# A change to a kernel

A Trainium2 kernel in raw Bass. Each change is traced through the code before it is run; then its result is given, and at the end why.

## The inputs

From the reference program:

~~~python
D_MODEL = 1024
BATCH = 1
SEQ = 128
DEPTH = 2
DEC_BATCH = 1
DEC_SEQ = 256
PAST_LEN = 128
GRID_W = 64
HEAD_DIM = 64
N_HEADS_NA = 8
WIN_ROWS = 8
WIN_COLS = 16
N_HEADS_SWA = 4
N_KV_SWA = 2
SWA_RADIUS = 128
SWA_BLOCK = 128
N_HEADS_RET = 4
RET_CHUNK = 128
CTX_Q_BLOCK = 128
WIDTH_NA = N_HEADS_NA * HEAD_DIM
WIDTH_SWA = N_HEADS_SWA * HEAD_DIM
WIDTH_KV_SWA = N_KV_SWA * HEAD_DIM
WIDTH_RET = N_HEADS_RET * HEAD_DIM
IN_SPLITS = (WIDTH_NA, WIDTH_NA, WIDTH_NA, WIDTH_SWA, WIDTH_KV_SWA, WIDTH_KV_SWA,
             WIDTH_RET, WIDTH_RET, WIDTH_RET, WIDTH_RET, D_MODEL, D_MODEL, D_MODEL)
IN_COLS = sum(IN_SPLITS)
N_GROUPS = 4
EXPERTS_PER_GROUP = 4
N_EXPERTS = N_GROUPS * EXPERTS_PER_GROUP
TOP_K_EXPERT = 2
D_EXPERT = D_MODEL // 4
ROPE_BASE = 10000.0
EPS = 1e-6
kernel_name = "hybrid_dit_natten_swa_retention_hmoe_step"
F32 = jnp.float32
~~~

The reference program's inputs, by name, type and shape:

~~~text
x_prompt: float32 [1, 128, 1024]
x_sample: float32 [1, 256, 1024]
c: float32 [1, 1024]
cache_na_k: float32 [1, 2, 8, 128, 64]
cache_na_v: float32 [1, 2, 8, 128, 64]
cache_swa_k: float32 [1, 2, 2, 128, 64]
cache_swa_v: float32 [1, 2, 2, 128, 64]
state_ret: float32 [1, 2, 2, 4, 64, 64]
c_ctx: float32 [1024]
ada_w: float32 [2, 1024, 6144]
ada_b: float32 [2, 6144]
norm1_g: float32 [2, 1024]
norm2_g: float32 [2, 1024]
w_in: float32 [2, 1024, 6144]
na_rpb: float32 [2, 8, 15, 31]
swa_sink: float32 [2, 4]
ret_decay: float32 [2, 2, 4]
ret_norm_g: float32 [2, 256]
w_br_na: float32 [2, 512, 1024]
w_br_swa: float32 [2, 256, 1024]
w_br_ret: float32 [2, 256, 1024]
w_out: float32 [2, 1024, 1024]
router_group_w: float32 [2, 1024, 4]
router_group_b: float32 [2, 4]
router_expert_w: float32 [2, 1024, 16]
router_expert_b: float32 [2, 16]
w_gate: float32 [2, 16, 1024, 256]
w_up: float32 [2, 16, 1024, 256]
w_down: float32 [2, 16, 256, 1024]
final_norm_g: float32 [1024]
~~~

## The kernel

This version passes the check below. Parts that the changes do not touch are left out, as marked.

~~~python
from contextlib import ExitStack
import numpy as np
import concourse.bass as bass
from concourse import mybir
F32 = mybir.dt.float32
F32R = mybir.dt.float32r
U32 = mybir.dt.uint32
I32 = mybir.dt.int32
ALU = mybir.AluOpType
ACT = mybir.ActivationFunctionType
AX_X = mybir.AxisListType.X
P = 128
D = 1024
DEPTH = 2
TILES = 3
TOK = TILES * P
KT = D // P
GRID_W = 64
HD = 64
# ... lines 20 to 24 left out
N_EXP, N_GRP, D_EXP = 16, 4, 256
IN_COLS = 6144
EPS = 1e-6
NEG = -1e30
CAP = 96
EXTRA = 7
ALL_BLOCKS = N_EXP + EXTRA
BLOCKS = -(-ALL_BLOCKS * CAP // P)
QA, KA, VA, QS, KS, VS, QR, KR, VR, GR = 0, 512, 1024, 1536, 1792, 1920, 2048, 2304, 2560, 2816
Z_COLS = 3072
CH = 256
SLOTS = 4
Z_CHUNKS = Z_COLS // CH
# ... lines 38 to 62 left out
EXPERT_SLOTS = SLOTS + 4
# ... lines 64 to 85 left out
C_IDENT, C_COS, C_SIN = 0, 128, 192
# ... lines 87 to 91 left out
C_BEFORE = 1108
C_ONE = 1236
C_BLOCK = 1237
C_GROUP = 1253
# ... lines 96 to 98 left out
C_END = 1412
# ... lines 100 to 140 left out
def build(nc, a, out):
    ctx = ExitStack()
    with ctx:
        def sb(name, shape, dtype=F32):
            return ctx.enter_context(nc.sbuf_tensor(name, shape, dtype))
        def sem(name):
            return ctx.enter_context(nc.semaphore(name))
        x = sb("x", [P, TILES, D])
        h_hi = sb("h_hi", [P, KT, TOK], F32R)
# ... lines 150 to 152 left out
        arena = sb("arena", [P, 60 * 256])
        hT = arena[:, 0:KT * TOK].rearrange("p (k n) -> p k n", k=KT)
        zt = arena[:, 0:TILES * Z_COLS].rearrange("p (t c) -> p t c", t=TILES)
        def gate_tile(f):
            if f < 3:
                at = (1, 2, 0)[f] * Z_COLS + KA
            elif f < 18:
                at = 9216 + (0, 1, 4, 5, 2, 3, 6, 7, 8, 9, 10, 11, 12, 13, 14)[f - 3] * TOK
            elif f < 21:
                at = (f - 18) * Z_COLS + KA + TOK
            else:
                at = (f - 21) * Z_COLS + KR
# ... lines 165 to 168 left out
        ret_g = arena[:, 14976:15232]
        bias_turned = arena[:, 11904:11904 + HEADS_NA * 384].rearrange("p (h c) -> p h c", c=384)
        xg = arena[0:CAP, 0:4096].rearrange("p (b c) -> p b c", b=4)
        yb = arena[0:CAP, 4096:8192].rearrange("p (b c) -> p b c", b=4)
# ... lines 173 to 179 stand in the diff
        r16 = arena[:, 4328:4520].rearrange("p (n t e) -> p n t e", n=4, t=TILES)
        lo = arena[:, 4520:4580].rearrange("p (t c) -> p t c", t=TILES)
        rmod = arena[:, 4608:4656].rearrange("p (t e) -> p t e", e=16)
        hot_rmod = arena[:, 4656:4752].rearrange("p (k t e) -> p k t e", k=2, e=16)
        lane = arena[:, 4752:4758].rearrange("p (k t) -> p k t", k=2)
# ... lines 185 to 191 stand in the diff
        yg = arena[:, 0:6144].rearrange("p (k t c) -> p k t c", k=2, t=TILES)
        ring = sb("ring", [P, SLOTS, KT, CH])
        def slot_tile(slot):
# ... lines 195 to 197 left out
            at = arena[:, 10496 + 2048 * n:10496 + 2048 * (n + 1)] if n < 2 else biasT[:, 2048 * (n - 2):2048 * (n - 1)]
# ... lines 199 to 207 left out
        xn = work[:, 0:3072].rearrange("p (t c) -> p t c", t=TILES)
# ... lines 209 to 219 left out
        cst = sb("cst", [P, C_END])
# ... lines 221 to 233 left out
        shift = sb("shift", [P, 2, KT, 2])
        scale = sb("scale", [P, 2, KT, 2])
        ssq = sb("ssq", [P, 2 * TILES])
        msq = sb("msq", [P, TILES])
        rstd = sb("rstd", [P, TILES])
        ssq12 = sb("ssq12", [P, 12])
        msq12 = sb("msq12", [P, 12])
        rstd12 = sb("rstd12", [P, 12])
        mhalf = sb("mhalf", [P, 12])
        zero1 = sb("zero1", [P, 1])
        rw = sb("rw", [P, KT, 20])
        rb = sb("rb", [P, 20])
# ... lines 246 to 266 left out
        token_i = ctx.enter_context(nc.sbuf_tensor("token_i", [P, ALL_BLOCKS], U32))
        extra_i = ctx.enter_context(nc.sbuf_tensor("extra_i", [1, EXTRA + 2], I32))
        fing = biasT[:, 0:D]
        ps = ctx.enter_context(nc.psum_tensor("ps", [P, 8, 512], F32))
        ident = cst[:, C_IDENT:C_IDENT + P]
# ... lines 272 to 289 left out
        mod_ready = sem("mod_ready")
        gb_psum, GB = sem("gb_psum"), 8
        gb_ready = sem("gb_ready")
        x_ready, XR = sem("x_ready"), 6
        out_tile = sem("out_tile")
        x_half = sem("x_half")
# ... lines 296 to 305 stand in the diff
        whi_ready, wlo_ready = sem("whi_ready"), sem("wlo_ready")
# ... lines 307 to 342 left out
        ret_ssq = sem("ret_ssq")
        rsq_ready = sem("rsq_ready")
# ... lines 345 to 352 left out
        zT_part = sem("zT_part")
# ... lines 354 to 360 stand in the diff
        hot_ready = sem("hot_ready")
        rank_psum = sem("rank_psum")
# ... lines 363 to 367 left out
        tokens_ready = sem("tokens_ready")
# ... lines 369 to 400 left out
        SCALED = (0, 1, 2, 3, 8, 9, 13, 14)
# ... lines 402 to 408 left out
        MODS = [(0, 0), (0, 1), (0, 3), (0, 4), (1, 0), (1, 1), (1, 3), (1, 4)]
# ... lines 410 to 415 stand in the diff
        def gate_weights(w, q):
            return w[:, q % 2].rearrange("p k c -> p (k c)").rearrange("p (k n) -> p k n", n=P)
        def hi_quarter(eng, l, seg, c, q):
# ... lines 419 to 422 left out
            if q == 1:
                before = (seg, l, c - 1) if c else {"z": ("out", l - 1, 3), "g": ("z", l, Z_CHUNKS - 1),
# ... lines 425 to 429 left out
            if seg in ("g", "br"):
                j, k0 = q // 2, 4 * (q % 2)
# ... lines 432 to 434 left out
        def lo_quarter(eng, l, seg, c, q):
            n = SPLIT[seg] + c
            eng.wait_ge(whi_ready, l * QUARTERS + (4 * n + q + 1))
            if seg in ("g", "br"):
                j, k0 = q // 2, 4 * (q % 2)
# ... lines 440 to 519 left out
        def _(pe):
# ... lines 521 to 548 left out
            def broadcast_attn_gate(l, n):
                pe.wait_ge(ada_row, ADA_ROW[l, 2] + 1)
                if n:
                    pe.wait_ge(gb_ready, l * GB + n)
                at = row_of(l, 2) + n % 2 * 512
                pe.matmul(ps[:, 7, :], cst[:, C_GROUP + n // 2:C_GROUP + n // 2 + 1].to_broadcast([P, P]),
                          mrow[:, at:at + 512], start=True, stop=True).then_inc(gb_psum, 1)
# ... lines 556 to 572 stand in the diff
            pe.wait_ge(cst_loaded, 16)
            pe.wait_ge(gains_loaded, 16 * 4 * DEPTH)
            pe.transpose(ps[:, 7, 0:96], gain_rows, cst[0:96, C_IDENT:C_IDENT + 96]).then_inc(cols_psum, 1)
            ada_chunk(0, 1, 0)
            ada_chunk(0, 1, 1)
# ... lines 578 to 591 stand in the diff
                        pe.wait_ge(small_loaded, l * SMALL_L + SMALL_L)
                        pe.wait_ge(mod_ready, MODS.index((l, 3)) + 1)
                    for n, bank in enumerate(BIAS_BANK):
# ... lines 595 to 841 left out
                for s in range(4):
                    for q in range(4):
# ... lines 844 to 847 left out
                        for t in range(TILES):
                            for n, (zx, wx) in enumerate(((h_hi, w_hi), (h_hi, w_lo), (h_lo, w_hi))):
                                mm = pe.matmul(ps[:, 3 * (s // 2) + t, :], zx[:, k, t * P:(t + 1) * P],
                                               wx[:, q % 2].rearrange("p k c -> p (k c)"),
                                               start=(k == 0 and n == 0), stop=(k == KT - 1 and n == 2))
# ... lines 853 to 893 stand in the diff
                                          cst[0:CAP, C_IDENT:C_IDENT + CAP])
# ... lines 895 to 964 left out
        def _(dve):
            count = [0]
            def link(ins):
                count[0] += 1
                ins.then_inc(dve_chain, 1)
            def linked():
                dve.wait_ge(dve_chain, count[0])
            def bcast(ap, shape, axis):
                return ap.unsqueeze(axis).to_broadcast(shape)
# ... lines 974 to 1011 left out
            for l in range(DEPTH):
                def done(item):
                    dve.wait_ge(chunk_done, SEQ[item] + 1)
                def ada_rows(ll, sec, half):
                    done(("ada", ll, sec, 2 * half + 1))
                    at = row_of(ll, sec) + half * 512
                    dve.tensor_copy(mrow[:, at:at + 512], ps[:, ada_bank(ll, sec, half), :]).then_inc(ada_row, 1)
                def attn_gate_rows(n):
                    dve.wait_ge(adab_loaded, l * 64 + 32)
                    dve.wait_ge(gb_psum, l * GB + n + 1 + 1)
                    row = gb[:, n // 2, n % 2 * 512:(n % 2 + 1) * 512]
                    dve.tensor_tensor(row, row, ps[:, 7, :], ALU.add).then_inc(gb_ready, 1)
                def moe_gate_rows():
                    dve.wait_ge(adab_loaded, l * 64 + 64)
# ... lines 1026 to 1032 stand in the diff
                def modulation(ll, sec):
                    m = MODS.index((ll, sec))
                    dve.wait_ge(mod_psum, m + 1)
                    v = ps[:, 7, 0:256].rearrange("p (b j r) -> p j b r", b=2, r=32)[:, :, :, 0:2]
                    which = sec // 3
                    bias = bcast(modb[:, ll, sec - sec // 3, :].rearrange("p (j b) -> p j b", b=2), [P, 4, 2, 2], 3)
                    if sec % 3 == 0:
                        dve.tensor_tensor(shift[:, which].rearrange("p (j b) c -> p j b c", b=2), v, bias, ALU.add).then_inc(mod_ready, 1)
                        return
                    link(dve.tensor_tensor(scale[:, which].rearrange("p (j b) c -> p j b c", b=2), v, bias, ALU.add))
                    linked()
                    dve.scalar_tensor_tensor(out=scale[:, which], in0=scale[:, which], scalar=1.0,
# ... lines 1045 to 1052 stand in the diff
                        mod_row_copy(0, 0)
                        modulation(0, 0)
                        ada_rows(0, 1, 1)
                        mod_row_copy(0, 1)
                        modulation(0, 1)
                    if which == 0:
# ... lines 1059 to 1071 stand in the diff
                    dve.wait_ge(split_hi, l * 4 + r + 1)
                    dve.tensor_tensor(h_lo[:, 2 * r:2 * r + 2, :], hT[:, 2 * r:2 * r + 2, :],
                                      h_hi[:, 2 * r:2 * r + 2, :].bitcast(F32), ALU.subtract).then_inc(split_lo, 1)
# ... lines 1075 to 1088 left out
                def rotated():
                    dve.wait_ge(zt_act, l * ZD + 3)
                    for n, (odd, tab) in enumerate(((0, C_COS), (1, C_SIN), (0, C_SIN), (1, C_COS))):
                        src = zt[:, 1:3, QS + odd:QS + 384:2].rearrange("p t (h i) -> p t h i", i=32)
# ... lines 1093 to 1340 left out
                def x_update(s):
# ... lines 1342 to 1345 left out
                    at = s % 2 * CH
# ... lines 1347 to 1353 left out
                def x_tile(t):
# ... lines 1355 to 1360 left out
                    dve.wait_ge(out_read, l * 5 + 2 + t + 1)
                    dve.scalar_tensor_tensor(out=x[:, t, 512:D], in0=tmp, scalar=0.5, in1=x[:, t, 512:D],
                                             op0=ALU.mult, op1=ALU.add).then_inc(x_ready, 1)
                for s in range(4):
                    for q in range(4):
                        if s or q >= 2:
                            lo_quarter(dve, l, "out", s, q)
                        if s == 2 and q % 2 == 1:
# ... lines 1369 to 1375 stand in the diff
                iota4 = cst[:, C_IOTA:C_IOTA + 4]
                def one_hot(values, n, iota, maximum, tmp, idx, out_hot):
                    link(dve.tensor_reduce(maximum, values, AX_X, ALU.max))
# ... lines 1379 to 1384 left out
                    link(dve.tensor_reduce(idx, tmp, AX_X, ALU.min))
# ... lines 1386 to 1396 stand in the diff
                dve.tensor_tensor(r4[:, 2], g, bcast(r1[:, 0, :], [P, TILES, 4], 2), ALU.subtract).then_inc(router_sub, 1)
                e4 = lo[:, :, 4:20].rearrange("p t (g e) -> p t g e", e=4)
                em = r16[:, 0]
# ... lines 1400 to 1403 left out
                link(dve.tensor_tensor(em.rearrange("p t (g e) -> p t g e", e=4), em.rearrange("p t (g e) -> p t g e", e=4),
                                       bcast(r4[:, 0], [P, TILES, 4, 4], 3), ALU.add))
                linked()
                one_hot(em, 16, iota16, r1[:, 2, :], r16[:, 1], r1[:, 1, :], r16[:, 2])
# ... lines 1408 to 1414 stand in the diff
                linked()
# ... lines 1416 to 1420 left out
                link(dve.reciprocal(r1[:, 6, :], r1[:, 5, :]))
# ... lines 1422 to 1467 stand in the diff
                link(dve.tensor_tensor(first, slot_f[:, :, :], lane, ALU.subtract))
                linked()
                tokens6 = [P, 2 * TILES, ALL_BLOCKS]
                link(dve.tensor_tensor(at_block[:, :, 1], bcast(cst[:, C_BLOCKS:C_BLOCKS + ALL_BLOCKS], tokens6, 1),
                                       bcast(first.rearrange("p k t -> p (k t)"), tokens6, 2), ALU.is_equal))
                dve.tensor_tensor(at_lane.rearrange("p k t n -> p (k t) n"), bcast(cst[:, C_LANE:C_LANE + CAP], [P, 2 * TILES, CAP], 1),
                                  bcast(lane.rearrange("p k t -> p (k t)"), [P, 2 * TILES, CAP], 2), ALU.is_equal).then_inc(places_ready, 1)
# ... lines 1475 to 1487 left out
                link(dve.tensor_copy(extra_i[0:1, 0:1], ends[0:1, 15:16]))
                link(dve.tensor_copy(extra_i[0:1, 1:1 + EXTRA], ownerf[0:1, :]))
# ... lines 1490 to 1498 stand in the diff
                linked()
                def block_gate(b):
                    return dve.scalar_tensor_tensor(out=slot_gate[:, b % 2], in0=gb[0:CAP, 0, :], scalar=slot_ctx[:, b:b + 1],
# ... lines 1502 to 1575 left out
                for t in range(TILES):
                    dve.wait_ge(yg_loaded[t], l * 32 + 32)
                    link(dve.tensor_tensor(yg[:, 0, t], yg[:, 0, t], yg[:, 1, t], ALU.add))
# ... lines 1579 to 1587 stand in the diff
        def _(act):
            act.dma_start(x[:, 0, :], a["x_prompt"][0]).then_inc(x_loaded, 16)
            act.dma_start(x[:, 1:3, :], a["x_sample"][0].rearrange("(t p) d -> p t d", p=P)).then_inc(x_loaded, 16)
            for ll in range(DEPTH):
                at = 48 * ll
                for n, name in enumerate(("norm1_g", "norm2_g")):
                    act.dma_start(gain_rows[at + 8 * n:at + 8 * n + 8, :], a[name][ll].rearrange("(k p) -> k p", p=P)).then_inc(gains_loaded, 16)
# ... lines 1595 to 1607 left out
            def decay(step):
# ... lines 1609 to 1611 left out
                for h in range(h0, h0 + 2):
                    n = ll * 8 + h
                    act.activation(dec[:, ll, h, :], once[:, 256:384], ACT.Exp,
                                   scale=lg[:, n:n + 1]).then_inc(act_init, 1)
                    act.activation(back[:, ll * 4 + h, :], once[:, 384:512], ACT.Exp,
                                   scale=lg[:, n + 4:n + 5]).then_inc(act_init, 1)
            act.wait_ge(x_loaded, 32)
            def squares(ready, by_tile=False):
                for t in range(TILES):
                    act.wait_ge(x_ready, ready - (TILES - 1 - t if by_tile else 0))
# ... lines 1622 to 1644 stand in the diff
                for c in range(Z_CHUNKS):
# ... lines 1646 to 1741 left out
                for t in range(TILES):
                    squares_of_half(0, t).then_inc(ssq_step, 1)
                for t in range(TILES):
                    act.wait_ge(x_ready, l * XR + 2 + t)
                    squares_of_half(1, t).then_inc(ssq_ready, 1)
                norm(1)
# ... lines 1748 to 1754 stand in the diff
                act.activation(r1[:, 4, :], r1[:, 4, :], ACT.Exp).then_inc(router_exp, 1)
                def inputs_copied(e):
# ... lines 1757 to 1759 left out
                    act.activation(hgT[:, e % 2, 0:4, :].rearrange("p k n -> p (k n)"), ps[:, 0, 0:4 * CAP],
                                   ACT.Copy).then_inc(hg_act, 1)
# ... lines 1762 to 1797 left out
                with act.If(extra > 0):
                    act.wait_ge(y_stored[0], l * Y_STORES[0] + Y_STORES[0])
                    with act.Fori(0, EXTRA) as n:
                        row = act.snap(n * CAP + N_EXP * CAP)
                        act.wait_ge(ov_g, l * EXTRA + n + 1)
                        act.activation(act_t[:, 0], ps[:, 2, 0:2 * CAP], ACT.Tanh, scale=0.5).then_inc(ov_t, 1)
                        act.wait_ge(ov_ye, l * EXTRA + n + 1)
                        act.dma_start(a["ys"][bass.ds(row, CAP)], yb[:, 0, :]).then_inc(ov_ys, 16)
# ... lines 1806 to 1808 left out
                    act.sem_inc(ov_ys, 16 * EXTRA)
# ... lines 1810 to 1820 stand in the diff
                loads = [
                    (rw[:, :, 0:4], a["router_group_w"][row].rearrange("a (k p) c -> p (a k) c", p=P)),
                    (rw[:, :, 4:20], a["router_expert_w"][row].rearrange("a (k p) c -> p (a k) c", p=P)),
# ... lines 1824 to 1839 left out
                for rp in range(2):
                    for h in range(HEADS_NA):
# ... lines 1842 to 1844 left out
                        src = bass.AP(tensor=a["na_rpb_flat"].tensor, offset=off,
                                      ap=[[1, GRID_W], [RPB_W, 6], [1, GRID_W]])
                        pool.dma_start(bias_turned[rp * GRID_W:(rp + 1) * GRID_W, h, :].rearrange("p (s c) -> p s c", s=6),
                                     src).then_inc(small_loaded, 16)
            for l in range(DEPTH):
                def gate_bias(section):
                    for c in range(2):
                        pool.dma_start(gb[:, c, :], a["ada_b"][bass.ds(l, 1), section * D:(section + 1) * D].to_broadcast([P, D])
                                       ).then_inc(adab_loaded, 16)
# ... lines 1854 to 1860 stand in the diff
                pool.wait_ge(init_dve, 14)
# ... lines 1862 to 1871 left out
                if l == 0:
                    fill = BLOCKS - N_EXP * CAP // P
                    pool.dma_start(a["ys"][N_EXP * CAP:BLOCKS * P].rearrange("(b p) d -> p b d", p=P),
                                   x[:, 0:1, :].to_broadcast([P, fill, D])).then_inc(filled, 16)
# ... lines 1876 to 1889 stand in the diff
                pool.wait_ge(filled, 16)
                pool.wait_ge(tokens_ready, l + 1)
                pool.wait_ge(xs_stored, l * 16 + 16)
                def load_block(b):
                    pool.indirect_dma_start(xg[:, b % 4, :], None, a["xs"],
                                            bass.IndirectOffsetOnAxis(ap=token_i[0:CAP, b:b + 1], axis=0)).then_inc(xg_loaded[b % 4], 16)
# ... lines 1896 to 1924 left out
                for t in range(TILES):
                    for k in range(2):
# ... lines 1927 to 1933 stand in the diff
            pool.dma_start(out["y_sample"][0].rearrange("(t p) d -> p t d", p=P), xn[:, 1:3, :]).then_inc(stored, 16)
            pool.wait_ge(kv_stored, DEPTH * KV_L)
            pool.wait_ge(state_stored, DEPTH * 16)
# ... lines 1937 to 1952 left out
    for name, shape in _OUTS.items():
# ... lines 1954 to 1959 left out
~~~

## The check

Each version is built for the chip and then run in the instruction-level simulator with its race detector on. The run must end, and the outputs must be finite and agree with the reference within bounds. A version can fail by a data race, a semaphore race, a deadlock, NaN or inf, wrong values, a read of memory that it has not written, or a refusal by the build. The simulator fills memory that was never written with NaN and refuses most reads of bytes that still belong to an earlier tile. The race detector takes semaphore waits and drains, with what follows from them, as order. Queue order serves between TensorE's matmuls and transposes, except in the row-tile case below; on another engine it does not order a compute instruction's write after an earlier compute instruction's read, whatever the distance. It also counts as data races, when nothing orders them, two engines on one PSUM bank and 32-partition quadrant, reads included; two matmuls from different row tiles of one tiling mode into one bank and quadrant; and two Pool instructions in which different Q7 cores both read or both write the same 16 partitions, the cores being counted from each operand's start partition. A wait on an engine's compute instruction covers its earlier compute instructions. Most reads of SBUF or PSUM bytes last written under another tensor's name are refused, padding included.

## Change 1, to the kernel above

~~~diff
--- before.py
+++ after.py
@@ -173,7 +173,7 @@
         hgT = arena[:, 8192:8192+16*CAP].rearrange("p (b k n) -> p b k n", b=2, k=KT)
         act_t = arena[:, 9728:9728+4*CAP].rearrange("p (b c) -> p b c", b=2)
         aT = arena[:, 10112:10112+4*CAP].rearrange("p (b c) -> p b c", b=2)
-        hotsum = arena[:, 4096:4144].rearrange("p (t e) -> p t e", e=16)
+        hotsum = arena[:, 6144:6144 + 144].rearrange("p (t e) -> p t e", e=16)
         e16 = arena[:, 4144:4208].rearrange("p (n e) -> p n e", e=16)
         owner = arena[:, 4208:4208 + 16 * EXTRA].rearrange("p (n e) -> p n e", e=16)
         ownerf = arena[:, 4320:4320 + EXTRA]
@@ -185,7 +185,6 @@
         first = arena[:, 4758:4764].rearrange("p (k t) -> p k t", k=2)
         at_lane = arena[:, 4768:4768 + 6 * CAP].rearrange("p (k t n) -> p k t n", k=2, t=TILES)
         at_block = arena[:, 5536:5536 + 12 * ALL_BLOCKS].rearrange("p (kt v n) -> p kt v n", v=2, n=ALL_BLOCKS)
-        loT = arena[0:20, 6144:6144 + TOK]
         slot_w = arena[0:CAP, 14656:14656 + ALL_BLOCKS]
         slot_ctx = arena[0:CAP, 14688:14688 + ALL_BLOCKS]
         spare = arena[0:1, 14592:14592 + 4 * EXTRA]
@@ -296,10 +295,9 @@
         ssq_ready, SSQ = sem("ssq_ready"), 6
         ssq_step = sem("ssq_step")
         pool_step = sem("pool_step")
-        POOL_L = 3
-        rstd_ready, RS = sem("rstd_ready"), 2
+        rstd_ready, RS = sem("rstd_ready"), 4
         xn_ready, XN = sem("xn_ready"), 6
-        xT_psum, XT = sem("xT_psum"), 16
+        xT_psum, XT = sem("xT_psum"), 32
         hT_dve, HT = sem("hT_dve"), 16
         hT_act = sem("hT_act")
         split_hi, split_lo = sem("split_hi"), sem("split_lo")
@@ -354,7 +352,6 @@
         zT_ready = sem("zT_ready")
         z_hi, z_lo = sem("z_hi"), sem("z_lo")
         out_read = sem("out_read")
-        loT_psum, loT_ready = sem("loT_psum"), sem("loT_ready")
         lo_psum = sem("lo_psum")
         h2_psum = sem("h2_psum")
         h2_ready = sem("h2_ready")
@@ -410,6 +407,27 @@
         MROW = {0: 0, 1: 0, 2: 0, 3: 1, 4: 0, 5: 1}
         def ada_bank(l, sec, half):
             return 5 + half if l == 0 and sec < 2 else 6
+        def turned(l, which, k, c):
+            if (l, which) == (0, 0):
+                return 2 * k + 2
+            return l * XT + 16 * which + KT * c + (k | (1 if c else 3)) + 1
+        def normed(l, which, k, c):
+            if (l, which) == (0, 0):
+                return (hT_act if k % 2 else hT_dve), 2 * (k // 2) + c + 1
+            if c == 0:
+                return (hT_act if k // 4 else hT_dve), l * HT + 8 * which + k % 4 + 1
+            return (hT_act if k // 2 % 2 else hT_dve), l * HT + 8 * which + 4 + 2 * (k // 4) + k % 2 + 1
+        def tile_turned(k, t):
+            if t == 0:
+                return ps[:, k // 4, (k % 4) * P:(k % 4 + 1) * P]
+            at = k % 2 * 256 + (t - 1) * P
+            return ps[:, 2 + k // 2, at:at + P]
+        def part_turned(l, which, k, c):
+            if (l, which) == (0, 0):
+                return ps[:, k, P * c:(P, TOK)[c]]
+            if c == 0:
+                return tile_turned(k, 0)
+            return ps[:, 2 + k // 2, k % 2 * 256:k % 2 * 256 + 256]
         def row_of(l, sec):
             return D if (l, sec) == (0, 1) else D * MROW[sec]
         SPLIT = {"z": 0, "g": Z_CHUNKS, "br": Z_CHUNKS + G_CHUNKS, "out": Z_CHUNKS + G_CHUNKS + 4}
@@ -556,17 +574,28 @@
             def broadcast_moe_gate(l):
                 for cnd in range(2):
                     for half in range(2):
-                        pe.matmul(ps[:, 4 + 2 * cnd + half, :], cst[:, C_GROUP + cnd:C_GROUP + cnd + 1].to_broadcast([P, P]),
+                        pe.matmul(ps[:, 2 * cnd + half, :], cst[:, C_GROUP + cnd:C_GROUP + cnd + 1].to_broadcast([P, P]),
                                   mrow[:, row_of(l, 5) + half * 512:row_of(l, 5) + (half + 1) * 512],
                                   start=True, stop=True).then_inc(gb_psum, 1)
-            def norm_transposes(l, which, k0, k1):
-                pe.wait_ge(xn_ready, l * XN + 3 * which + 3)
+            def first_transposes(k0, k1):
+                pe.wait_ge(xn_ready, 3)
                 for k in range(k0, k1):
                     if k == KT - 1:
-                        pe.wait_ge(mod_ready, MODS.index((l, 3 * which + 1)) + 1)
+                        pe.wait_ge(mod_ready, MODS.index((0, 1)) + 1)
                     for t in range(TILES):
                         mm = pe.transpose(ps[:, k, t * P:(t + 1) * P], xn[:, t, k * P:(k + 1) * P], ident)
-                    mm.then_inc(xT_psum, 1)
+                        if t != 1:
+                            mm.then_inc(xT_psum, 1)
+            def norm_transposes(l, which):
+                pe.wait_ge(mod_ready, MODS.index((l, 3 * which + 1)) + 1)
+                for t in range(TILES):
+                    pe.wait_ge(xn_ready, l * XN + 3 * which + t + 1)
+                    if which:
+                        pe.wait_ge(out_read, l * 5 + (5 if t else 2))
+                    for k in range(KT):
+                        mm = pe.transpose(tile_turned(k, t), xn[:, t, k * P:(k + 1) * P], ident)
+                        if t != 1:
+                            mm.then_inc(xT_psum, 1)
             pe.wait_ge(init_dve, 3)
             for c in range(4):
                 ada_chunk(0, 0, c)
@@ -578,14 +607,17 @@
             pe.wait_ge(cols_ready, 1)
             pe.wait_ge(group_ready, 1)
             mod_sums(0, 0)
-            norm_transposes(0, 0, 0, 5)
+            first_transposes(0, 5)
             ada_chunk(0, 1, 2)
             mod_columns(0, 0)
             ada_chunk(0, 1, 3)
             mod_sums(0, 1)
             mod_columns(0, 1)
             for l in range(DEPTH):
-                norm_transposes(l, 0, 0 if l else 5, KT)
+                if l:
+                    norm_transposes(l, 0)
+                else:
+                    first_transposes(5, KT)
                 def bias_rows_turned(part):
                     if part == 0:
                         pe.wait_ge(zt_dve, l * ZD + ZD + 1)
@@ -853,41 +885,36 @@
                             if s == 3 and q == 3 and t < TILES - 1:
                                 mm.then_inc(out_tile, 1)
                         mm.then_inc(quarter_done if q < 3 else chunk_done, 1)
-                pe.wait_ge(out_read, l * 5 + 5)
-                norm_transposes(l, 1, 0, KT)
+                norm_transposes(l, 1)
+                pe.wait_ge(*normed(l, 1, 3, 0))
+                pe.wait_ge(*normed(l, 1, 7, 0))
                 for k in range(KT):
-                    pe.wait_ge(hT_act if k % 2 else hT_dve, l * HT + 8 + 2 * (k // 2 + 1))
-                    mm = pe.matmul(ps[0:20, 0, 0:TOK], rw[:, k, :], hT[:, k, :], start=(k == 0), stop=(k == KT - 1))
-                mm.then_inc(loT_psum, 1)
+                    pe.matmul(ps[:, 6, 0:20], hT[:, k, 0:P], rw[:, k, :], start=(k == 0), stop=(k == KT - 1))
+                for k in range(KT):
+                    pe.wait_ge(*normed(l, 1, k, 1))
+                    for t in (1, 2):
+                        mm = pe.matmul(ps[:, 5 + t, 20:40], hT[:, k, t * P:(t + 1) * P], rw[:, k, :],
+                                       start=(k == 0), stop=(k == KT - 1))
+                mm.then_inc(lo_psum, 1)
                 for t in range(TILES):
                     for k in range(KT):
-                        mm = pe.transpose(ps[:, 2 + 2 * t + k // 4, (k % 4) * P:(k % 4 + 1) * P], hT[:, k, t * P:(t + 1) * P], ident)
+                        mm = pe.transpose(ps[:, 2 * t + k // 4, (k % 4) * P:(k % 4 + 1) * P], hT[:, k, t * P:(t + 1) * P], ident)
                     mm.then_inc(h2_psum, 1)
-                    if t == 0:
-                        pe.wait_ge(loT_ready, l + 1)
-                        for tt in range(TILES):
-                            mm = pe.transpose(ps[:, 1, tt * 20:(tt + 1) * 20], loT[:, tt * P:(tt + 1) * P],
-                                              cst[0:20, C_IDENT:C_IDENT + 20])
-                        mm.then_inc(lo_psum, 1)
                 ones = cst[:, C_ONE:C_ONE + 1].to_broadcast([P, P])
-                pe.wait_ge(hot_ready, l * 1 + 1)
-                for t in range(TILES):
-                    for before in range(t):
-                        pe.matmul(ps[:, 0, 64 + 16 * t:80 + 16 * t], ones, hotsum[:, before, :], start=(before == 0), stop=False)
-                    pe.matmul(ps[:, 0, 64 + 16 * t:80 + 16 * t], cst[:, C_BEFORE:C_BEFORE + P], hotsum[:, t, :],
-                              start=(t == 0), stop=True)
-                for t in range(TILES):
-                    mm = pe.matmul(ps[:, 0, 112:128], ones, hotsum[:, t, :], start=(t == 0), stop=(t == TILES - 1))
-                mm.then_inc(rank_psum, 1)
+                pe.wait_ge(hot_ready, l * 2 + 1)
+                pe.matmul(ps[:, 6, 64:128], cst[:, C_BEFORE:C_BEFORE + P], hotsum[:, 0:4, :].rearrange("p t e -> p (t e)"),
+                          start=True, stop=False)
+                pe.wait_ge(hot_ready, l * 2 + 2)
+                pe.matmul(ps[:, 6, 80:128], ones, hotsum[:, 0:9:4, :], start=False, stop=True).then_inc(rank_psum, 1)
                 pe.wait_ge(h2_ready, l * TILES + TILES)
+                broadcast_moe_gate(l)
                 pe.wait_ge(places_ready, l * 2 + 2)
                 for k in range(2):
                     for t in range(TILES):
-                        mm = pe.matmul(ps[0:CAP, 0, 128:128 + 2 * ALL_BLOCKS], at_lane[:, k, t, :],
+                        mm = pe.matmul(ps[0:CAP, 6, 128:128 + 2 * ALL_BLOCKS], at_lane[:, k, t, :],
                                        at_block[:, k * TILES + t].rearrange("p v n -> p (v n)"),
                                        start=(k == 0 and t == 0), stop=(k == 1 and t == TILES - 1))
                 mm.then_inc(token_psum, 1)
-                broadcast_moe_gate(l)
                 def expert_inputs(src):
                     for k in range(KT):
                         mm = pe.transpose(ps[:, k // 4, (k % 4) * CAP:(k % 4 + 1) * CAP], src[:, k * P:(k + 1) * P],
@@ -1026,7 +1053,7 @@
                     for n in range(4):
                         dve.wait_ge(gb_psum, l * GB + 4 + n + 1 + 1)
                         row = gb[:, n // 2, (n % 2) * 512:(n % 2 + 1) * 512]
-                        dve.tensor_tensor(row, row, ps[:, 4 + n, :], ALU.add).then_inc(gb_ready, 1)
+                        dve.tensor_tensor(row, row, ps[:, n, :], ALU.add).then_inc(gb_ready, 1)
                 def mod_row_copy(ll, sec):
                     dve.wait_ge(mod_sum, MODS.index((ll, sec)) + 1)
                     dve.tensor_copy(mod_rows, ps[:, 7, 0:256]).then_inc(mod_rows_ready, 1)
@@ -1045,8 +1072,8 @@
                                              in1=bcast(gain[:, ll, which, :], [P, KT, 2], 2),
                                              op0=ALU.add, op1=ALU.mult).then_inc(mod_ready, 1)
                 def norm(which):
-                    dve.wait_ge(rstd_ready, l * RS + which + 1)
                     for t in range(TILES):
+                        dve.wait_ge(rstd_ready, l * RS + 2 * which + (2 if t == TILES - 1 else 1))
                         dve.tensor_scalar(xn[:, t, :], x[:, t, :], rstd[:, t:t + 1], None, ALU.mult).then_inc(xn_ready, 1)
                     if l == 0 and which == 0:
                         ada_rows(0, 1, 0)
@@ -1059,13 +1086,25 @@
                         for q in range(2):
                             lo_quarter(dve, l, "z", 0, q)
                     dve.wait_ge(mod_ready, MODS.index((l, 3 * which + 1)) + 1)
-                    for k in range(0, KT, 2):
-                        dve.wait_ge(xT_psum, l * XT + 8 * which + k + 1)
-                        for c, (n0, n1) in enumerate(((0, P), (P, TOK))):
-                            dve.tensor_scalar(hT[:, k, n0:n1], ps[:, k, n0:n1], scale[:, which, k, c:c + 1], shift[:, which, k, c:c + 1],
-                                              ALU.mult, ALU.add).then_inc(hT_dve, 1)
-                        if which == 0 and k:
-                            low_part(k // 2 - 1)
+                    def piece(k, c):
+                        n0, n1 = ((0, P), (P, TOK))[c]
+                        dve.wait_ge(xT_psum, turned(l, which, k, c))
+                        dve.tensor_scalar(hT[:, k, n0:n1], part_turned(l, which, k, c), scale[:, which, k, c:c + 1], shift[:, which, k, c:c + 1],
+                                          ALU.mult, ALU.add).then_inc(hT_dve, 1)
+                    if l or which:
+                        for k in range(4):
+                            piece(k, 0)
+                        for k in (0, 1, 4, 5):
+                            piece(k, 1)
+                        if which == 0:
+                            for r in range(3):
+                                low_part(r)
+                    else:
+                        for k in range(0, KT, 2):
+                            piece(k, 0)
+                            piece(k, 1)
+                            if k:
+                                low_part(k // 2 - 1)
                     if which == 0:
                         low_part(3)
                 def low_part(r):
@@ -1369,7 +1408,6 @@
                             x_update(q // 2)
                 for t in range(TILES):
                     x_tile(t)
-                dve.wait_ge(x_ready, l * XR + 4)
                 dve.wait_ge(x_half, l * 2 + 2)
                 norm(1)
                 iota16 = cst[:, C_IOTA:C_IOTA + 16]
@@ -1386,11 +1424,11 @@
                     linked()
                     link(dve.tensor_tensor(out_hot, tmp, bcast(idx, [P, TILES, n], 2), ALU.is_equal))
                     linked()
-                dve.wait_ge(loT_psum, l + 1)
-                dve.tensor_copy(loT, ps[0:20, 0, 0:TOK]).then_inc(loT_ready, 1)
+                link(dve.memset(hotsum[:, 3, :], 0.0))
                 dve.wait_ge(lo_psum, l * 1 + 1)
-                link(dve.tensor_tensor(lo[:, :, :], ps[:, 1, 0:60].rearrange("p (t c) -> p t c", t=TILES),
-                                       bcast(rb[:, :], [P, TILES, 20], 1), ALU.add))
+                link(dve.tensor_tensor(lo[:, 0:2, :], ps[:, 6, 0:40].rearrange("p (t c) -> p t c", t=2),
+                                       bcast(rb[:, :], [P, 2, 20], 1), ALU.add))
+                link(dve.tensor_tensor(lo[:, 2, :], ps[:, 7, 20:40], rb[:, :], ALU.add))
                 linked()
                 g = lo[:, :, 0:4]
                 one_hot(g, 4, iota4, r1[:, 0, :], r4[:, 0], r1[:, 1, :], r4[:, 1])
@@ -1408,7 +1446,11 @@
                 link(dve.scalar_tensor_tensor(out=em, in0=r16[:, 2], scalar=2 * NEG, in1=em, op0=ALU.mult, op1=ALU.add))
                 linked()
                 one_hot(em, 16, iota16, r1[:, 3, :], r16[:, 1], r1[:, 1, :], r16[:, 3])
-                dve.tensor_tensor(hotsum[:, :, :], r16[:, 2], r16[:, 3], ALU.add).then_inc(hot_ready, 1)
+                dve.tensor_tensor(hotsum[:, 0:TILES, :], r16[:, 2], r16[:, 3], ALU.add).then_inc(hot_ready, 1)
+                dve.wait_ge(hot_ready, l * 2 + 1)
+                link(dve.tensor_tensor(hotsum[:, 4, :], hotsum[:, 0, :], hotsum[:, 1, :], ALU.add))
+                linked()
+                dve.tensor_tensor(hotsum[:, 8, :], hotsum[:, 4, :], hotsum[:, 2, :], ALU.add).then_inc(hot_ready, 1)
                 dve.tensor_tensor(r1[:, 4, :], r1[:, 3, :], r1[:, 2, :], ALU.subtract).then_inc(router_sub, 1)
                 dve.wait_ge(router_exp, l * 2 + 1)
                 link(dve.tensor_reduce(r1[:, 5, :], r4[:, 2], AX_X, ALU.add))
@@ -1422,46 +1464,43 @@
                 linked()
                 link(dve.tensor_tensor(r1[:, 7, :], r1[:, 6, :], r1[:, 4, :], ALU.mult))
                 dve.wait_ge(rank_psum, l * 1 + 1)
-                rank = ps[:, 0, 64:112].rearrange("p (t e) -> p t e", t=TILES)
-                counts = ps[:, 0, 112:128]
+                rank = ps[:, 6, 64:112].rearrange("p (t e) -> p t e", t=TILES)
+                counts = ps[:, 6, 112:128]
+                hots = r16[:, 2:4]
                 link(dve.tensor_scalar(e16[:, 0, :], counts, CAP + 0.5, None, ALU.is_gt))
+                link(dve.tensor_scalar(rmod, rank, CAP - 0.5, None, ALU.is_gt))
                 for n in (2, 3):
                     linked()
                     link(dve.scalar_tensor_tensor(out=e16[:, 0, :], in0=counts, scalar=n * CAP + 0.5, in1=e16[:, 0, :],
                                                   op0=ALU.is_gt, op1=ALU.add))
-                linked()
-                link(dve.tensor_copy(e16[:, 1, :], e16[:, 0, :]))
+                    link(dve.scalar_tensor_tensor(out=rmod, in0=rank, scalar=n * CAP - 0.5, in1=rmod, op0=ALU.is_gt, op1=ALU.add))
                 for n, shift_by in enumerate((1, 2, 4, 8)):
                     linked()
-                    src, dst = e16[:, 1 + n % 2, :], e16[:, 2 - n % 2, :]
+                    src, dst = e16[:, (0, 2, 1, 2)[n], :], e16[:, 2 - n % 2, :]
                     link(dve.tensor_tensor(dst[:, shift_by:16], src[:, shift_by:16], src[:, 0:16 - shift_by], ALU.add))
                     link(dve.tensor_copy(dst[:, 0:shift_by], src[:, 0:shift_by]))
+                    if n == 0:
+                        link(dve.scalar_tensor_tensor(out=rmod, in0=rmod, scalar=-float(CAP), in1=rank, op0=ALU.mult, op1=ALU.add))
+                    if n == 1:
+                        link(dve.tensor_tensor(hot_rmod, hots, bcast(rmod, [P, 2, TILES, 16], 1), ALU.mult))
+                    if n == 2:
+                        link(dve.tensor_reduce(lane, hot_rmod, AX_X, ALU.add))
+                    if n == 3:
+                        link(dve.tensor_tensor(r16[:, 0], rank, bcast(cst[:, C_BLOCK:C_BLOCK + 16], [P, TILES, 16], 1), ALU.add))
                 linked()
                 ends = e16[:, 1, :]
-                link(dve.tensor_tensor(e16[:, 3, :], ends, e16[:, 0, :], ALU.subtract))
-                linked()
-                link(dve.tensor_scalar(e16[:, 3, :], e16[:, 3, :], float(N_EXP - 1), float(CAP), ALU.add, ALU.mult))
-                linked()
-                link(dve.tensor_tensor(e16[:, 3, :], e16[:, 3, :], cst[:, C_BLOCK:C_BLOCK + 16], ALU.subtract))
-                link(dve.tensor_tensor(r16[:, 0], rank, bcast(cst[:, C_BLOCK:C_BLOCK + 16], [P, TILES, 16], 1), ALU.add))
+                link(dve.scalar_tensor_tensor(out=e16[:, 3, :], in0=ends, scalar=float(N_EXP - 1), in1=e16[:, 0, :],
+                                              op0=ALU.add, op1=ALU.subtract))
+                linked()
+                link(dve.scalar_tensor_tensor(out=e16[:, 3, :], in0=e16[:, 3, :], scalar=float(CAP), in1=cst[:, C_BLOCK:C_BLOCK + 16],
+                                              op0=ALU.mult, op1=ALU.subtract))
                 linked()
                 link(dve.scalar_tensor_tensor(out=r16[:, 1], in0=rank, scalar=CAP - 0.5, in1=bcast(e16[:, 3, :], [P, TILES, 16], 1),
                                               op0=ALU.is_gt, op1=ALU.mult))
                 linked()
                 link(dve.tensor_tensor(r16[:, 0], r16[:, 0], r16[:, 1], ALU.add))
                 linked()
-                link(dve.tensor_scalar(rmod, rank, CAP - 0.5, None, ALU.is_gt))
-                for n in (2, 3):
-                    linked()
-                    link(dve.scalar_tensor_tensor(out=rmod, in0=rank, scalar=n * CAP - 0.5, in1=rmod, op0=ALU.is_gt, op1=ALU.add))
-                linked()
-                link(dve.scalar_tensor_tensor(out=rmod, in0=rmod, scalar=-float(CAP), in1=rank, op0=ALU.mult, op1=ALU.add))
-                linked()
-                hots = r16[:, 2:4]
-                link(dve.tensor_tensor(hot_rmod, hots, bcast(rmod, [P, 2, TILES, 16], 1), ALU.mult))
-                linked()
                 link(dve.tensor_tensor(hots, hots, bcast(r16[:, 0], [P, 2, TILES, 16], 1), ALU.mult))
-                link(dve.tensor_reduce(lane, hot_rmod, AX_X, ALU.add))
                 linked()
                 link(dve.tensor_reduce(slot_f[:, :, :], hots, AX_X, ALU.add))
                 linked()
@@ -1490,9 +1529,9 @@
                 linked()
                 dve.tensor_copy(extra_i[0:1, 1 + EXTRA:2 + EXTRA], ends[0:1, 15:16]).then_inc(routed, 1)
                 dve.wait_ge(token_psum, l + 1)
-                dve.tensor_copy(token_i[0:CAP, :], ps[0:CAP, 0, 128:128 + ALL_BLOCKS]).then_inc(tokens_ready, 1)
-                link(dve.tensor_copy(slot_w, ps[0:CAP, 0, 128 + ALL_BLOCKS:128 + 2 * ALL_BLOCKS]))
-                link(dve.tensor_scalar(slot_ctx, ps[0:CAP, 0, 128:128 + ALL_BLOCKS], P - 0.5, None, ALU.is_lt))
+                dve.tensor_copy(token_i[0:CAP, :], ps[0:CAP, 6, 128:128 + ALL_BLOCKS]).then_inc(tokens_ready, 1)
+                link(dve.tensor_copy(slot_w, ps[0:CAP, 6, 128 + ALL_BLOCKS:128 + 2 * ALL_BLOCKS]))
+                link(dve.tensor_scalar(slot_ctx, ps[0:CAP, 6, 128:128 + ALL_BLOCKS], P - 0.5, None, ALU.is_lt))
                 moe_gate_rows()
                 dve.wait_ge(gb_ready, l * GB + GB)
                 link(dve.tensor_tensor(gb[:, 0, :], gb[:, 0, :], gb[:, 1, :], ALU.subtract))
@@ -1579,9 +1618,9 @@
                     linked()
                     dve.tensor_tensor(x[:, t, :], x[:, t, :], yg[:, 0, t], ALU.add).then_inc(x_ready, 1)
                 dve.wait_ge(x_ready, l * XR + XR + 1)
-            dve.wait_ge(rstd_ready, DEPTH * RS + 1)
             dve.wait_ge(stored, 16)
             for t in range(TILES):
+                dve.wait_ge(rstd_ready, DEPTH * RS + (2 if t == TILES - 1 else 1))
                 dve.scalar_tensor_tensor(out=xn[:, t, :], in0=x[:, t, :], scalar=rstd[:, t:t + 1], in1=fing,
                                          op0=ALU.mult, op1=ALU.mult).then_inc(fin_ready, 1)
         @block.scalar
@@ -1622,23 +1661,38 @@
                     act.activation(xn[:, t, :], x[:, t, :], ACT.Square, accum_out=ssq[:, t:t + 1]).then_inc(ssq_ready, 1)
             def squares_of_half(half, t):
                 at = slice(half * 512, (half + 1) * 512)
-                return act.activation(xn[:, t, at], x[:, t, at], ACT.Square, accum_out=ssq[:, half * TILES + t:half * TILES + t + 1])
+                return act.activation(xn[:, t, at], x[:, t, at], ACT.Square, scale=D ** -0.5, accum_out=ssq[:, half * TILES + t:half * TILES + t + 1])
             for l in range(DEPTH):
                 def done(item):
                     act.wait_ge(chunk_done, SEQ[item] + 1)
                 squares(l * XR + 1, l > 0)
                 def norm(which):
                     act.wait_ge(mod_ready, MODS.index((l, 3 * which + 1)) + 1)
-                    for k in range(1, KT, 2):
-                        act.wait_ge(xT_psum, l * XT + 8 * which + k + 1)
-                        for c, (n0, n1) in enumerate(((0, P), (P, TOK))):
-                            act.activation(hT[:, k, n0:n1], ps[:, k, n0:n1], ACT.Identity, scale=scale[:, which, k, c:c + 1],
-                                           bias=shift[:, which, k, c:c + 1]).then_inc(hT_act, 1)
+                    def piece(k, c):
+                        n0, n1 = ((0, P), (P, TOK))[c]
+                        act.wait_ge(xT_psum, turned(l, which, k, c))
+                        act.activation(hT[:, k, n0:n1], part_turned(l, which, k, c), ACT.Identity, scale=scale[:, which, k, c:c + 1],
+                                       bias=shift[:, which, k, c:c + 1]).then_inc(hT_act, 1)
+                    def high_part(r):
+                        act.wait_ge(*normed(l, 0, 2 * r, 1))
+                        act.wait_ge(*normed(l, 0, 2 * r + 1, 1))
+                        act.activation(h_hi[:, 2 * r:2 * r + 2, :], hT[:, 2 * r:2 * r + 2, :], ACT.Copy).then_inc(split_hi, 1)
+                    if l or which:
+                        for k in range(4, KT):
+                            piece(k, 0)
+                        for half in range(2):
+                            for k in (4 * half + 2, 4 * half + 3):
+                                piece(k, 1)
+                            if which == 0:
+                                high_part(half)
                         if which == 0:
-                            r = k // 2
-                            act.wait_ge(hT_dve, l * HT + 2 * r + 2)
-                            act.wait_ge(hT_act, l * HT + 2 * r + 2)
-                            act.activation(h_hi[:, 2 * r:2 * r + 2, :], hT[:, 2 * r:2 * r + 2, :], ACT.Copy).then_inc(split_hi, 1)
+                            high_part(2)
+                            high_part(3)
+                    else:
+                        for k in range(1, KT, 2):
+                            piece(k, 0)
+                            piece(k, 1)
+                            high_part(k // 2)
                 for q in range(2):
                     hi_quarter(act, l, "z", 0, q)
                 norm(0)
@@ -1748,7 +1802,7 @@
                 for t in range(TILES):
                     act.wait_ge(h2_psum, l * TILES + t + 1)
                     act.activation(xn[:, t, :].rearrange("p (k h q) -> p k h q", k=KT, h=2),
-                                   ps[:, 2 + 2 * t:4 + 2 * t, :].rearrange("p h (q k) -> p k h q", k=KT), ACT.Copy).then_inc(h2_ready, 1)
+                                   ps[:, 2 * t:2 * t + 2, :].rearrange("p h (q k) -> p k h q", k=KT), ACT.Copy).then_inc(h2_ready, 1)
                 act.wait_ge(router_sub, l * 2 + 1)
                 act.activation(r4[:, 2], r4[:, 2], ACT.Exp).then_inc(router_exp, 1)
                 act.wait_ge(router_sub, l * 2 + 2)
@@ -1810,11 +1864,18 @@
             squares(DEPTH * XR + 1, True)
         @block.gpsimd
         def _(pool):
-            def root(n, ready, src, mid, dst, width, mean, signal):
+            steps = [0]
+            def step(ins):
+                steps[0] += 1
+                ins.then_inc(pool_step, 1)
+                pool.wait_ge(pool_step, steps[0])
+            def root(ready, src, mid, dst, mean, signal):
                 pool.wait_ge(*ready)
-                pool.tensor_scalar(mid[:, :], src[:, 0:width], 1.0 / mean, EPS, ALU.mult, ALU.add).then_inc(pool_step, 1)
-                pool.wait_ge(pool_step, n)
-                pool.tensor_tensor(dst[:, :], mid[:, :], mhalf[:, 0:width], ALU.pow).then_inc(signal, 1)
+                step(pool.tensor_scalar(mid, src, 1.0 / mean, EPS, ALU.mult, ALU.add))
+                pool.tensor_tensor(dst, mid, mhalf[:, 0:dst.shape[-1]], ALU.pow).then_inc(signal, 1)
+            def norm_roots(ready):
+                for t0, t1 in ((0, TILES - 1), (TILES - 1, TILES)):
+                    root((ssq_ready, ready + t1), ssq[:, t0:t1], msq[:, t0:t1], rstd[:, t0:t1], D, rstd_ready)
             pool.wait_ge(init_dve, 1)
             def small(l):
                 row = bass.ds(l, 1)
@@ -1854,7 +1915,7 @@
                 pool.wait_ge(x_ready, l * XR + 1)
                 pool.memset(biasT[:, 0:HEADS_NA * BIAS_W].rearrange("p (h c) -> p h c", c=BIAS_W)[:, :, 0:P], 0.0).then_inc(bias_ready, 1)
                 pool.memset(biasT[:, HEADS_NA * BIAS_W:], 0.0).then_inc(bias_ready, 1)
-                root(l * POOL_L + 1, (ssq_ready, l * SSQ + 3), ssq, msq, rstd, 3, D, rstd_ready)
+                norm_roots(l * SSQ)
                 pool.wait_ge(chunk_done, SEQ["z", l, 1] + 1)
                 gate_bias(2)
                 small(l)
@@ -1876,14 +1937,16 @@
                 pool.wait_ge(state_ready, l * 10 + 2)
                 pool.dma_start(out["new_state"][0][bass.ds(l, 1)].rearrange("a r h d e -> (a r h d) e").rearrange("(n p) e -> p n e", p=P),
                                state_out[:, :, :, :].rearrange("p r b e -> p (r b) e")).then_inc(state_stored, 16)
-                root(l * POOL_L + 2, (ret_ssq, l * 1 + 1), ssq12, msq12, rstd12, 12, HD, rsq_ready)
+                root((ret_ssq, l * 1 + 1), ssq12[:, :], msq12[:, :], rstd12[:, :], HD, rsq_ready)
                 for j in range(KT):
                     pool.wait_ge(zT_part, l * 8 + j + 1)
                     pool.tensor_tensor(zT[:, j, :], zT[:, j, :], br_w[:, j % 2], ALU.add).then_inc(zT_ready, 1)
-                pool.wait_ge(ssq_step, l * 2 * TILES + TILES)
-                pool.wait_ge(ssq_ready, l * SSQ + 6)
-                pool.tensor_tensor(ssq[:, 0:TILES], ssq[:, 0:TILES], ssq[:, TILES:2 * TILES], ALU.add).then_inc(ssq_step, TILES)
-                root(l * POOL_L + 3, (ssq_step, l * 2 * TILES + 2 * TILES), ssq, msq, rstd, 3, D, rstd_ready)
+                pool.wait_ge(ssq_step, l * TILES + TILES)
+                step(pool.tensor_scalar(ssq[:, 0:TILES], ssq[:, 0:TILES], 1.0, EPS, ALU.mult, ALU.add))
+                for t0, t1 in ((0, TILES - 1), (TILES - 1, TILES)):
+                    pool.wait_ge(ssq_ready, l * SSQ + TILES + t1)
+                    step(pool.tensor_tensor(msq[:, t0:t1], ssq[:, t0:t1], ssq[:, TILES + t0:TILES + t1], ALU.add))
+                    pool.tensor_tensor(rstd[:, t0:t1], msq[:, t0:t1], mhalf[:, 0:t1 - t0], ALU.pow).then_inc(rstd_ready, 1)
                 gate_bias(5)
                 pool.wait_ge(h2_ready, l * TILES + TILES)
                 pool.dma_start(a["xs"].rearrange("(t p) d -> p t d", p=P), xn).then_inc(xs_stored, 16)
@@ -1927,7 +1990,7 @@
                         pool.indirect_dma_start(yg[:, k, t], None, a["ys"],
                                                 bass.IndirectOffsetOnAxis(ap=slot_i[:, k, t:t + 1], axis=0)).then_inc(yg_loaded[t], 16)
             pool.dma_start(fing, a["final_norm_g"].unsqueeze(0).to_broadcast([P, D])).then_inc(stored, 16)
-            root(DEPTH * POOL_L + 1, (ssq_ready, DEPTH * SSQ + 3), ssq, msq, rstd, 3, D, rstd_ready)
+            norm_roots(DEPTH * SSQ)
             pool.wait_ge(fin_ready, 1)
             pool.dma_start(out["y_prompt"][0], xn[:, 0, :]).then_inc(stored, 16)
             pool.wait_ge(fin_ready, 3)
~~~

### Trace

1. The diff in order.
 - `hotsum` moves to arena 6144:6288 with nine rows of 16; `loT` goes.
 - `RS` becomes 4, `XT` 32; `POOL_L`, `loT_psum` and `loT_ready` go.
 - `turned`, `normed`, `tile_turned` and `part_turned` are new.
 - The MoE gate broadcast moves from banks 4-7 to 0-3.
 - PE norm transposes go tile by tile: tile 0 in banks 0-1, tiles 1-2 in banks 2-5.
 - Router logits come straight from `hT` into banks 6 and 7; h2 transposes use banks 0-5; rank takes two matmuls in bank 6; token sums go to bank 6.
 - DVE norm, logits, rank arithmetic and the final norm follow.
 - ACT norm, `squares_of_half` scale and h2 reads follow.
 - Pool's `root` counts its own steps; `norm_roots` signals twice.

2. `xT_psum` counts. For (0,0) each k gives two increments (t=0, t=2), so `2 * k + 2` means k finished: 2, 10, 16 for k=0, 4, 7. Each later norm gives 8 for t=0 and 8 for t=2, 16 in all and 32 a layer. For c=0, `(k | 3) + 1` is 4 or 8: a whole bank of four k. For c=1, k=0 waits 8+2 and k=7 waits 8+8: both k of bank `2 + k // 2`, with t=1 earlier in PE order. MATMULs complete in program order, as the Trainium skill's TensorE page states.

3. Can ACT and DVE meet in one bank? DVE takes c=0 k 0-3 (bank 0) and c=1 k 0,1,4,5 (banks 2, 4). ACT takes k 4-7 (bank 1) and 2,3,6,7 (banks 3, 5). The banks are disjoint and are read only after PE has finished them.

4. `normed` counts. DVE's order gives k=0..3 counts 1..4, then 0,1,4,5 counts 5..8; `4 + 2 * (k // 4) + k % 2 + 1` gives 5,6,7,8. ACT is alike. Does `high_part(1)` see c=0 of k=2,3, which DVE wrote? It names only ACT counts, but `high_part(0)` already waited for DVE 5 and 6, after DVE's 3 and 4. For k=4,5 c=0 is ACT's own, covered by the `hT_act` 6 wait in `high_part(1)`. `high_part(2)` then waits DVE 7 and 8. No DVE piece waits for ACT pieces, so there is no cycle; `low_part(r)` follows `split_hi`.

5. Banks before norm 1. Out projection uses `3 * (s // 2) + t`, banks 0-5. Tile 0 waits `out_read` l*5+2, tiles 1-2 wait l*5+5. The printed DVE order also puts all `x_tile` calls ahead of `norm(1)`, so `xn_ready` covers those reads. Earlier DVE reads of banks 6 and 7 are covered likewise, and ACT's by the `hT_act` waits.

6. The removed `dve.wait_ge(x_ready, l * XR + 4)`: what orders DVE's read of x[t] after its own write? ACT waits `l * XR + 2 + t` before squaring, Pool waits `ssq_ready` l*6+3+2 then +3, and DVE waits `rstd_ready` l*4+3 for t=0,1 and l*4+4 for t=2. Each tile's write lies before its rstd. The second half of xn is scratch for those same squares, so its overwrite is also ordered.

7. Pool. `ssq_step` is 3 a layer, and the wait is l*3+3. ssq holds sum/1024 through `scale=D ** -0.5`; EPS is added in place, stepped, then the other half is added, stepped, then raised. The mean square plus EPS is right. All operands start at partition 0, and each same-engine read after write has a `pool_step` wait with a running count. Reuse of `msq` passes through rstd, DVE, ACT and back to Pool's ssq wait. `dst.shape[-1]` is 2, 1 or 12, inside mhalf.

8. Logits. `hT[:, k, 0:P]` as stationary and `rw[:, k, :]` as moving give [128,20]. Tile 0 finishes its eight matmuls in bank 6 before t=1's `start` clears that bank's bits. Tile 2's simultaneous group is in bank 7. The PSUM page says bits are cleared, not data, so columns 0:20 stay. DVE reads 6,0:40 and 7,20:40, matching lo's three tiles; both `link`s precede `linked()`.

9. The h2 transposes overwrite banks 0-5. All c=1 pieces are waited for in the logit loop, and c=0 by `normed(l, 1, 3, 0)` and `(7, 0)`. ACT's `2 * t:2 * t + 2` matches.

10. Rank. Rows 0-3 through C_BEFORE fill columns 64:128, row 3 zero. Rows 0, 4, 8 hold h0, h0+h1 and h0+h1+h2; through ones they add to 80:96, 96:112 and 112:128. Tile 0 has no prefix, tile 2 gets two, counts get all three. The second matmul accumulates on bits the first set. `hotsum[:, 0:9:4, :]` stays [128,3,16] against an output of 48 columns: same element count, legal strides; whether the builder compares shapes is unstated. Unwritten rows 5-7 are never touched.

11. hotsum's bytes. yg ends at 6144, at_block at 5812, hgT starts at 8192; yb covers them but comes later. Earlier there is zt tile 2's Q, and DVE's memset follows its `xT_psum` waits for norm 1, behind PE's earlier work. `hot_ready` 2l+1 and 2l+2 are increments in DVE order; PE's first wait covers the memset too.

12. Rank arithmetic. The scan goes 0→2→1→2→1, so `ends` is row 1. rmod completes at n=0, hot_rmod at 1, lane at 2, r16[:,0] at 3, each after a `linked()`. e16 row 3 is (ends+15-e0)*CAP-block, as before. `hots` is overwritten only after hot_rmod was read. No instruction has two PSUM tensors.

13. The broadcast to banks 0-3 follows `h2_ready`, so ACT has read them. mrow was written before: DVE's earlier bank 6 reads precede norm 1, and `hot_ready` covers them. Do expert transposes into banks 0-1 overrun DVE's gate reads? Their waits are left out. In the earlier version DVE's slot_w and slot_ctx reads of bank 0 came after tokens_ready, so that code needed an order past them; the next printed signal on DVE is gb_ready. Nothing printed shows a failure. The token matmul in bank 6 waits places_ready, after the rank reads.

14. Final norm: `norm_roots(DEPTH * SSQ)` gives 9 and 10; DVE waits 9 for t=0,1 and 10 for t=2. `stored` 16 still precedes.

15. No printed line fails. The riskiest access is expert use of banks 0-1 against the moved gate rows; its closing line is unseen. Of the printed ones, the split `hT` reads are riskiest, closed by `high_part(0)`'s wait on DVE 5 and 6. The forecast is a pass, with a race over banks 0-3 as the leading alternative.

Verdict before the run: it passes the check (chance of passing: 80 in 100).

### Result

The version passed the check. It also gave the right result on a Trainium2 chip.

## Why change 1 passed

A near version failed with a data race:

~~~text
PsumBankConflict: PSUM bank conflict (core 0): Activation READ(ps) and the earlier PE WRITE(ps) both use PSUM bank 5, partitions 0-31, and nothing orders them: the earlier instruction is PE instruction #95 and engine Activation is only synchronized with PE instructions through #93.
Prior Instruction I-899 :  PE Matmult out=[dt.float32@ps_set+2816:[[4096, 128], [1, 128]]] in=[dt.float32@cst_set:[[1412, 128], [1, 128]], dt.float32@work_set+2688:[[3840, 128], [1, 128]]] start_tensor_calc=True stop_tensor_calc=True is_transpose=True tile_size=(128, 128) tile_position=(0, 0)  update:S[xT_psum]++1
[cut]
~~~

From that version to this one:

~~~diff
--- before.py
+++ after.py
@@ -410,5 +410,5 @@
         def turned(l, which, k, c):
             if (l, which) == (0, 0):
-                return 2 * k + c + 1
+                return 2 * k + 2
             return l * XT + 16 * which + KT * c + (k | (1 if c else 3)) + 1
         def normed(l, which, k, c):
~~~

The easiest place to break is the first norm, (0, 0). There `first_transposes` puts all three tiles of one k side by side in one bank, `ps[:, k, t * P:(t + 1) * P]`, and increments `xT_psum` twice per k, after t=0 and after t=2. A reader of `P * c:(P, TOK)[c]` with c=0 needs only tile 0's columns, but the bank is still being written. `return 2 * k + 2` makes both parts wait for the t=2 transpose.

The near version had `return 2 * k + c + 1`. For k=5, c=0 that is 11: ten increments from k=0 to 4, and one from tile 0 of k=5. The message fits exactly. `ps_set+2816` is 5*512 + 256, tile 2 of bank 5; `work_set+2688` is 2*1024 + 5*128, the same tile of `xn`. Activation, which takes odd k, is ordered through PE #93, and #95 is two instructions later. Columns 0:128 and 256:384 do not overlap. The rule is bank and quadrant, stated in the message and in the Trainium skill's PSUM page, reads included.

Later norms need no such change: tile 0 has banks 0-1, and `(k | 3) + 1` waits for the whole bank. DVE's k=6 in the near version likely had the same hazard; the message does not name it. For k=0 to 4 the `mod_ready` wait before the reads likely covers the whole bank, since PE runs `mod_columns(0, 1)` after `first_transposes(0, 5)`.

The trace in hindsight. Step 2 decides it: "`2 * k + 2` means k finished" recounts to 2, 10 and 16 for k=0, 4 and 7, the very count that the near version missed. Step 3 covers the later norms' banks; for (0, 0) the even/odd split of k between DVE and ACT keeps those two apart. Step 15 ranks the split `hT` reads as riskiest among the printed accesses; the near run shows a break at the first norm's wait instead, though step 2 had closed that. Step 13 rested on waits that are left out, and its account of when `mrow` was written rests on call sites that are left out. The pass settles its doubt over banks 0-3, and step 10's over operand shapes, for the checker.

To carry over. When a change adds semaphore increments part-way through filling a PSUM bank, check that each other engine's waits cover the last write of that bank and quadrant, not only the columns it reads, unless the later writes wait for that read.
